# A change to a kernel

A Trainium2 kernel in Tile. Each change is traced through the code before it is run; then its result is given, and at the end why.

## The inputs

From the reference program:

~~~python
D_MODEL = 1024
BATCH = 1
SEQ = 256
DEPTH = 2
MEM_LEN = 256
DA_HEADS = 8
DA_HEAD_DIM = 64
DA_V_DIM = 2 * DA_HEAD_DIM
DA_WIDTH = DA_HEADS * DA_V_DIM
QK_WIDTH = DA_HEADS * 2 * DA_HEAD_DIM
LAMBDA_INIT_SCALE = 0.1
CONV_WIDTH = 512
CONV_K = 3
MEM_HEADS = 4
MEM_HEAD_DIM = 128
MEM_WIDTH = MEM_HEADS * MEM_HEAD_DIM
N_BRANCH = 3
ROPE_THETA = 10000.0
Q_BLOCK = 128
N_EXPERTS = 16
N_GROUPS = 4
EXPERTS_PER_GROUP = N_EXPERTS // N_GROUPS
TOP_K = 2
D_FF_EXPERT = 512
EXPERT_BLOCK = 128
LN_EPS = 1e-5
RMS_EPS = 1e-5
DEEPNORM_ALPHA = (2 * DEPTH) ** 0.25
DEEPNORM_BETA = (8 * DEPTH) ** -0.25
IN_SIZES = (QK_WIDTH, QK_WIDTH, DA_WIDTH, CONV_WIDTH, CONV_WIDTH, CONV_WIDTH, MEM_WIDTH, N_BRANCH * D_MODEL)
IN_COLS = sum(IN_SIZES)
IN_SPLITS = tuple(sum(IN_SIZES[:i + 1]) for i in range(len(IN_SIZES) - 1))
kernel_name = 'hybrid_diffattn_shortconv_memxattn_grouped_moe'
~~~

The reference program's inputs, by name, type and shape:

~~~text
x: float32 [1, 256, 1024]
mem: float32 [1, 256, 1024]
positions: int32 [1, 256]
w_in: float32 [2, 1024, 8192]
lambda_q1: float32 [2, 64]
lambda_k1: float32 [2, 64]
lambda_q2: float32 [2, 64]
lambda_k2: float32 [2, 64]
diff_subln_g: float32 [2, 128]
conv_w: float32 [2, 3, 512]
w_mem_kv: float32 [2, 1024, 1024]
w_br_attn: float32 [2, 1024, 1024]
w_br_conv: float32 [2, 512, 1024]
w_br_mem: float32 [2, 512, 1024]
w_out: float32 [2, 1024, 1024]
ln1_g: float32 [2, 1024]
ln1_b: float32 [2, 1024]
ln2_g: float32 [2, 1024]
ln2_b: float32 [2, 1024]
w_router: float32 [1024, 16]
router_bias: float32 [16]
w_exp_gate: float32 [2, 16, 1024, 512]
w_exp_up: float32 [2, 16, 1024, 512]
w_exp_down: float32 [2, 16, 512, 1024]
~~~

## The kernel

This version passes the check below. Parts that the changes do not touch are left out, as marked.

~~~python
import math
from contextlib import ExitStack, nullcontext
import numpy as np
import concourse.bass as bass
import concourse.tile as tile
from concourse import mybir
from concourse.bass import ds
from concourse._compat import with_exitstack
F32 = mybir.dt.float32
F32R = mybir.dt.float32r
BF = mybir.dt.bfloat16
I32 = mybir.dt.int32
AF = mybir.ActivationFunctionType
OP = mybir.AluOpType
AX = mybir.AxisListType
PE = mybir.EngineType.PE
D = 1024
S = 256
DEPTH = 2
H = 8
KD = D // 128
E = 16
EG = 4
CAP = 64
FF = 512
ALPHA = (2 * DEPTH) ** 0.25
EPS = 1e-5
NEG = -1.0e30
LAM = [0.8 - 0.6 * math.exp(-0.3 * l) for l in range(DEPTH)]
TWO_PI = 2.0 * math.pi
C1 = 6.28125
C2 = float(np.float32(math.floor((TWO_PI - C1) * 2 ** 20) / 2 ** 20))
C3 = float(np.float32(TWO_PI - C1 - C2))
MAGIC = 12582912.0
REV = (0, 0, 0, 1)
WARM = 20
WARM2 = 0
FILL = 20700
MTE = 14
IFE = 15
MAN = None
PU = 3
PG = 3
PH = 1
PA = 1
PC = 1
PD = 1
NU = 5
BETWEEN = 3
AHEAD = 8
MORE = 3
STEADY = 9
HL_BUFS = 6
S_BUFS = 12
X_BUFS = 3
L_BUFS = 15
@with_exitstack
def trunk(ctx: ExitStack, tc: tile.TileContext, x, mem, positions, w_in, lq1, lk1, lq2, lk2, subln, conv_w,
          w_kv, w_ba, w_bc, w_bm, w_out, ln1_g, ln1_b, ln2_g, ln2_b, w_router, r_bias, w_eg, w_eu, w_ed,
          cst, out):
    nc = tc.nc
    const = ctx.enter_context(tc.tile_pool(name="const", bufs=1))
    sb = ctx.enter_context(tc.tile_pool(name="sb", bufs=1))
    ps = ctx.enter_context(tc.tile_pool(name="ps", bufs=1, space=bass.MemoryType.PSUM))
    ctx.enter_context(tc.manual_schedule(engines={PE}))
    def bank(shape, tag="g", dtype=F32):
        return ps.tile(shape, dtype, name="ps_" + tag, tag=tag, bufs=4)
    def big(shape, dtype, name):
        return sb.tile(shape, dtype, name=name, tag="L", bufs=L_BUFS)
    def small(shape, dtype, name):
        return sb.tile(shape, dtype, name=name, tag="S", bufs=S_BUFS)
    def other(shape, dtype, name):
        return sb.tile(shape, dtype, name=name, tag="X", bufs=X_BUFS)
    def row_bcast(src, n):
        return bass.AP(tensor=src.tensor, offset=src.offset, ap=[[0, 128], [1, n]])
    def ws(w, c0):
        return [((slice(0, 8),), w[:, c0:c0 + 256].rearrange("(k p) n -> p k n", p=128))], (8, 256)
    def mv(w, r0, c0):
        return [((slice(0, 4),), w[r0:r0 + 512, c0:c0 + 512].rearrange("(k p) n -> p k n", p=128))], (4, 512)
    def part(w):
        return [mv(w, 0, 0), mv(w, 512, 0) + (True,)]
    def rows(w, r0):
        return [((slice(0, 2),), w[r0:r0 + 256, :].rearrange("(k p) n -> p k n", p=128))], (2, 1024)
    plan = []
    def plan_mem(l):
        plan.extend([ws(w_kv[l], 0), ws(w_kv[l], 256), mv(w_kv[l], 0, 512), mv(w_kv[l], 512, 512)])
    for l in range(DEPTH):
        wi = w_in[l]
        plan_mem(l)
        for p in range(4):
            plan += [ws(wi, p * 256), ws(wi, 1024 + p * 256)]
            if p % 2 == 0:
                c = 2048 + (p // 2) * 512
                plan += [mv(wi, 0, c), mv(wi, 512, c)]
        plan += [ws(wi, 4608), ws(wi, 4864)]
        for j in range(2):
            plan += [ws(wi, 4096 + j * 256), ws(wi, 3584 + j * 256), ws(wi, 3072 + j * 256)]
        for j in range(4):
            c = j * 256
            plan += [ws(wi, 5120 + i * 1024 + c) for i in range(3)]
            if 0 < j < 3:
                plan.append(rows(w_out[l], c - 256))
            plan.append(ws(w_ba[l], c))
            plan.append(([((slice(0, 4),), w_bc[l][:, c:c + 256].rearrange("(k p) n -> p k n", p=128)),
                          ((slice(4, 8),), w_bm[l][:, c:c + 256].rearrange("(k p) n -> p k n", p=128))],
                         (8, 256)))
        plan += [rows(w_out[l], 512), rows(w_out[l], 768)]
        plan += part(w_eg[l][0])
        for e in range(E):
            if e + 1 < E:
                plan += part(w_eu[l][e]) + part(w_eg[l][e + 1])
            if e + 2 == E:
                plan += part(w_eu[l][e + 1])
            plan += [mv(w_ed[l][e], 0, 0), mv(w_ed[l][e], 0, 512)]
    raws = {}
    state = {"fetched": 0, "taken": 0, "ahead": AHEAD}
    def fetch():
        i = state["fetched"]
        if i >= len(plan):
            return
        state["fetched"] = i + 1
        parts, (a, b) = plan[i][:2]
        t = sb.tile([128, a, b], F32, name="raw", tag="L", bufs=L_BUFS)
        for (sl,), src in parts:
            nc.sync.dma_start(t[:, sl, :], src)
        raws[i] = t
    def ahead(n=None):
        if n is not None:
            state["ahead"] = n
        while state["fetched"] < min(len(plan), state["taken"] + state["ahead"]):
            fetch()
    def after(ins):
        return tc.issue_after(ins.ins) if ins is not None else nullcontext()
    halves, ready = [], []
    def pump(n=1):
        while n > 0:
            if not halves:
                i = state["taken"]
                if i == len(plan):
                    return
                state["taken"] = i + 1
                raw = raws.pop(i)
                a, b = plan[i][1]
                for h in range(2):
                    if (a, b) == (8, 256):
                        halves.append((raw[:, :, h * 128:(h + 1) * 128], [128, 8, 128], False))
                    else:
                        halves.append((raw[:, h * (a // 2):(h + 1) * (a // 2), :], [128, a // 2, b],
                                       h == 1 and len(plan[i]) > 2))
            src, shape, _ = halves.pop(0)
            hi = sb.tile(shape, F32R, name="hi", tag="hi", bufs=HL_BUFS)
            lo = sb.tile(shape, F32R, name="lo", tag="lo", bufs=HL_BUFS)
            with after(state.get("act")):
                nc.scalar.activation(hi, src, AF.Copy)
            with after(state.get("dve")):
                nc.vector.tensor_tensor(lo, src, hi.bitcast(F32), op=OP.subtract)
            ready.append((hi, lo))
            n -= 1
            if halves and halves[0][2]:
                ready.append(halves.pop()[0])
            if not halves:
                ahead()
    def use():
        if not ready:
            pump()
        return ready.pop(0)
    def take():
        return use(), use()
    def split(hi, lo, src, scale=None):
        if scale is None:
            return (nc.scalar.activation(hi, src, AF.Copy),
                    nc.vector.tensor_tensor(lo, src, hi.bitcast(F32), op=OP.subtract))
        nc.scalar.activation(hi, src, AF.Copy, scale=scale)
        nc.vector.scalar_tensor_tensor(lo, src, scale, hi.bitcast(F32), op0=OP.mult, op1=OP.subtract)
    mm = nc.tensor.matmul
    def ws_block(dst, w, act, k0=0, n=8):
        (wh, wl), (ah, al) = w, act
        for k in range(n):
            mm(dst, wh[:, k0 + k, :], ah[:, k, :], start=(k == 0), stop=False)
            mm(dst, wh[:, k0 + k, :], al[:, k, :], start=False, stop=False)
        for k in range(n):
            mm(dst, wl[:, k0 + k, :], ah[:, k, :], start=False, stop=(k == n - 1))
    ones = const.tile([128, 128], F32, name="ones")
    jp = const.tile([128, 128], I32, name="jp")
    nc.gpsimd.iota(jp, pattern=[[1, 128]], base=0, channel_multiplier=-1)
    mts = {}
    def load_mem(l, eng):
        mt = big([128, 2, D], F32, "mt")
        for t in range(2):
            eng.dma_start(mt[:, t, :], mem[0, t * 128:(t + 1) * 128, :])
        mts[l] = mt
    load_mem(0, nc.sync)
    fetch()
    fetch()
    xt = big([128, 2, D], F32, "xt")
    for t in range(2):
        nc.sync.dma_start(xt[:, t, :], x[0, t * 128:(t + 1) * 128, :])
    ahead()
    posi = small([128, S], I32, "posi")
    nc.scalar.dma_start(posi, row_bcast(positions[0], S))
    cc = const.tile([128, 2], F32, name="cc")
    nc.scalar.dma_start(cc, cst)
    prow = small([62, 128], F32, "prow")
    r0 = 0
    for a, n in ((subln, DEPTH), (conv_w.rearrange("l i (b p) -> (l i b) p", p=128), 12 * DEPTH),
                 (ln1_g.rearrange("l (k p) -> (l k) p", p=128), KD * DEPTH),
                 (ln1_b.rearrange("l (k p) -> (l k) p", p=128), KD * DEPTH),
                 (lq1, 1), (lk1, 1), (lq2, 1), (lk2, 1)):
        src = a if n > 1 else bass.AP(tensor=a.tensor, offset=a.offset, ap=[[128, 1], [1, 128]])
        nc.gpsimd.dma_start(prow[r0:r0 + n, :], src)
        r0 += n
    wr_raw = small([128, KD, E], F32, "wr_raw")
    nc.gpsimd.dma_start(wr_raw, w_router.rearrange("(k p) e -> p k e", p=128))
    rb = const.tile([128, E], F32, name="rb")
    nc.gpsimd.dma_start(rb, row_bcast(r_bias, E))
    i64 = const.tile([128, CAP], F32, name="i64")
    nc.gpsimd.iota(i64, pattern=[[1, CAP]], base=1, channel_multiplier=0, allow_small_or_imprecise_dtypes=True)
    dec16 = const.tile([128, E], F32, name="dec16")
    nc.gpsimd.iota(dec16, pattern=[[-1, E]], base=E, channel_multiplier=0, allow_small_or_imprecise_dtypes=True)
    ident = const.tile([128, 128], F32, name="ident")
    nc.vector.tensor_scalar(ident, jp, 0.0, None, op0=OP.is_equal)
    identb = const.tile([128, 128], BF, name="identb")
    nc.vector.tensor_copy(identb, ident)
    before = const.tile([128, 128], BF, name="before")
    nc.vector.tensor_scalar(before, jp, 0.0, None, op0=OP.is_gt)
    cmask = const.tile([128, 128], F32, name="cmask")
    nc.vector.tensor_scalar(cmask, jp, 0.0, NEG, op0=OP.is_gt, op1=OP.mult)
    onesb = const.tile([128, 128], BF, name="onesb")
    nc.vector.memset(onesb, 1.0)
    nc.gpsimd.memset(ones, 1.0)
    mhalf = const.tile([128, 4], F32, name="mhalf")
    nc.gpsimd.memset(mhalf, -0.5)
    cmask2 = cmask[:, None, :].to_broadcast([128, 2, 128])
    def transposed(src):
        th, tl = big([128, KD, S], F32R, "th"), big([128, KD, S], F32R, "tl")
        for k in range(0, KD, 2):
            b = bank([128, 2, S])
            for a in range(2):
                for t in range(2):
                    nc.tensor.transpose(b[:, a, t * 128:(t + 1) * 128],
                                        src[:, t, (k + a) * 128:(k + a + 1) * 128], ident)
            state["last"] = split(th[:, k:k + 2, :], tl[:, k:k + 2, :], b)
        return th, tl
    def gain_shift(g, b):
        gb = big([128, 2, D], F32, "gb")
        nc.gpsimd.dma_start(gb[:, 0, :], row_bcast(g, D))
        nc.gpsimd.dma_start(gb[:, 1, :], row_bcast(b, D))
        return gb
    def rsqrt(v):
        nc.gpsimd.tensor_scalar(v, v, EPS, None, op0=OP.add)
        nc.gpsimd.tensor_tensor(v, v, mhalf[:, 0:1], op=OP.pow)
    def residual(xt, acc, st, t):
        sm = sb.tile([128, 2], F32, name="rsum", bufs=2)
        nm, rstd = st[:, 0, t:t + 1], st[:, 1, t:t + 1]
        for c in range(2):
            v = xt[:, t, c * 512:(c + 1) * 512]
            nc.vector.scalar_tensor_tensor(v, v, ALPHA, acc[c], op0=OP.mult, op1=OP.add, accum_out=sm[:, c:c + 1])
        nc.vector.tensor_scalar(nm, sm[:, 0:1], sm[:, 1:2], -1.0 / D, op0=OP.add, op1=OP.mult)
        sq = small([128, D], BF, "sqx")
        nc.scalar.activation(sq, xt[:, t, :], AF.Square, bias=nm, accum_out=rstd)
        nc.gpsimd.tensor_scalar(rstd, rstd, 1.0 / D, EPS, op0=OP.mult, op1=OP.add)
        nc.gpsimd.tensor_tensor(rstd, rstd, mhalf[:, 0:1], op=OP.pow)
    def normalise(dst, src, st, gb, t, step=D):
        nc.vector.scalar_tensor_tensor(dst[:, t, :], src[:, t, :], st[:, 0, t:t + 1], gb[:, 0, :],
                                       op0=OP.add, op1=OP.mult)
        for c in range(0, D, step):
            v, b = dst[:, t, c:c + step], gb[:, 1, c:c + step]
            nc.vector.scalar_tensor_tensor(v, v, st[:, 1, t:t + 1], b, op0=OP.mult, op1=OP.add)
    kv = {}
    def mem_units(l):
# ... lines 271 to 281 left out
        yield from mv_units(act, vm)
    def mv_units(act, dsts):
        ah, al = act
        b = [bank([128, 512]) for _ in range(2)]
# ... lines 286 to 302 left out
    for _ in range(NU):
# ... lines 304 to 306 left out
    for _ in units:
# ... lines 308 to 313 left out
    for name, quarter in (("sin", 0.0), ("cos", 0.25)):
# ... lines 315 to 329 left out
        tab = const.tile([128, S], F32, name=name)
# ... lines 331 to 338 left out
    def columns():
        b = bank([128, 62])
        nc.tensor.transpose(b, prow, ident[0:62, 0:62])
        pcol = const.tile([128, 62], F32, name="pcol")
        nc.vector.tensor_copy(pcol, b)
        lpr = const.tile([128, 2], F32, name="lpr")
# ... lines 345 to 348 left out
        for l in range(DEPTH):
            wg, wb = const.tile([128, KD, E], F32, name=f"wr{l}"), small([128, KD, E], F32, "wb")
# ... lines 351 to 355 left out
        par["subs"] = const.tile([128, DEPTH], F32, name="subs")
# ... lines 357 to 359 left out
    def sums(lpr, wbs):
        lexp = const.tile([128, 2, DEPTH], F32, name="lexp")
# ... lines 362 to 365 left out
        nlam = par["nlam"] = const.tile([128, DEPTH], F32, name="nlam")
# ... lines 367 to 370 left out
        mm(b, ones, wbs, start=True, stop=True)
        wsum = par["wsum"] = const.tile([128, DEPTH, E], F32, name="wsum")
        nc.scalar.activation(wsum, b[:, 0], AF.Copy)
        bw = par["bw"] = const.tile([128, DEPTH, E], F32, name="bw")
        nc.vector.tensor_tensor(bw, b[:, 1], rb[:, None, :].to_broadcast([128, DEPTH, E]), op=OP.add)
    def proj(l, xT, qk, vt, br, late2):
        def one():
            b = bank([128, 2, S])
            w = take()
            for i in range(2):
                ws_block(b[:, i, :], w[i], xT)
                yield 2600
            return b
# ... lines 384 to 423 left out
    def softmax_parts(b, width, scale, n=2):
        st = sb.tile([128, 3, 2], F32, name="smm", bufs=4)
        nc.vector.tensor_reduce(st[:, 0, :n], b, axis=AX.X, op=OP.max)
        nc.vector.tensor_scalar(st[:, 0, :n], st[:, 0, :n], -scale, None, op0=OP.mult)
        p = small([128, n, width], F32, "p")
        for c in range(n):
            nc.scalar.activation(p[:, c, :], b[:, c, :], AF.Exp, scale=scale, bias=st[:, 0, c:c + 1],
                                 accum_out=st[:, 1, c:c + 1])
        nc.vector.reciprocal(st[:, 2, :n], st[:, 1, :n])
        return p, st[:, 2, :]
    def attention(l, p, qk, vt, yT, fill, values):
# ... lines 435 to 437 left out
        for h in range(2):
            st = sb.tile([128, 3, 2, 2], F32, name="sm", bufs=4)
# ... lines 440 to 487 left out
        ss = sb.tile([128, 2, 2], F32, name="ss", bufs=2)
# ... lines 489 to 536 left out
    def mixers(l, xT, done):
# ... lines 538 to 540 left out
        def late():
            yT.extend([big([128, KD, S], F32R, "yh"), big([128, KD, S], F32R, "yl")])
        def late2():
            if "c" in br:
                return
            ch, cl = big([128, KD, S], F32R, "ch"), big([128, KD, S], F32R, "cl")
            br["c"] = ch[:, 0:4, :], cl[:, 0:4, :]
            br["m"] = ch[:, 4:8, :], cl[:, 4:8, :]
        gen = proj(l, xT, qk, vt, br, late2)
        def fill(ns):
            while ns > 0:
                try:
                    ns -= next(gen)
                except StopIteration:
                    return
        def values(i):
            while (i, "v") not in qk:
                next(gen)
# ... lines 559 to 573 left out
        for _ in gen:
            pass
        acc = None
# ... lines 577 to 631 left out
        return acc
    def turn(xt, t, copies):
        rT = []
        for k in range(0, KD, 4):
# ... lines 636 to 645 left out
    def scores(l, rT, lt, t):
        b = bank([E, 128])
        for k in range(KD):
            mm(b, wr[l][:, k, :], rT[k // 4][:, k % 4, :], start=(k == 0), stop=(k == KD - 1))
        return nc.scalar.activation(lt[:, t * 128:(t + 1) * 128], b, AF.Copy)
    def route(l, lt, st):
        def rt(shape, name, dtype=F32):
            return sb.tile(shape, dtype, name=name)
# ... lines 654 to 664 left out
        T = range(2)
# ... lines 666 to 669 left out
        oh = [rt(sh, f"oh{i}") for i in range(2)]
        def first_of_max(src, i, dst):
            v.tensor_reduce(mx[:, i, :], src, axis=AX.X, op=OP.max)
            for t in T:
                v.scalar_tensor_tensor(key[:, t], src[:, t], col(i, t), dec16, op0=OP.is_equal, op1=OP.mult)
            v.tensor_reduce(mx[:, 2 + i, :], key, axis=AX.X, op=OP.max)
            for t in T:
                v.tensor_scalar(dst[:, t], key[:, t], col(2 + i, t), None, op0=OP.is_equal)
# ... lines 678 to 692 left out
        slot = rt(sh, "slot")
        v.scalar_tensor_tensor(slot, b[:, 0:2, :], 1.0, asb, op0=OP.add, op1=OP.mult)
        warm(WARM2)
        yield slot
        cnti = rt([128, 1], "cnti", I32)
        v.tensor_reduce(cnti, b[:, 2, :], axis=AX.X, op=OP.max)
        g = nc.gpsimd
        w2, w1 = mx[:, 4, :], mx[:, 5, :]
        g.tensor_tensor(w2, mx[:, 1, :], mx[:, 0, :], op=OP.subtract)
        nc.scalar.activation(w2, w2, AF.Exp)
        g.tensor_scalar(w1, w2, 1.0, None, op0=OP.add)
        v.reciprocal(w1, w1)
        g.tensor_tensor(w2, w2, w1, op=OP.mult)
        gx, rem = rt(sh, "gx"), rt(sh, "rem")
        g.tensor_tensor(gw, oh[0], w1[:, :, None].to_broadcast(sh), op=OP.mult)
        g.tensor_tensor(rem, oh[1], w2[:, :, None].to_broadcast(sh), op=OP.mult)
        g.tensor_tensor(gw, gw, rem, op=OP.add)
        gp = rt([128, 2, E, 3], "gp", BF)
        g.tensor_copy(gp[:, :, :, 0], gw)
        g.tensor_tensor(rem, gw, gp[:, :, :, 0], op=OP.subtract)
        g.tensor_copy(gp[:, :, :, 1], rem)
        g.tensor_tensor(rem, rem, gp[:, :, :, 1], op=OP.subtract)
        g.tensor_copy(gp[:, :, :, 2], rem)
        g.tensor_scalar(gx, slot, CAP + 0.5, 1.0 / ALPHA, op0=OP.is_ge, op1=OP.mult)
        g.tensor_tensor(gx, gx, gw, op=OP.mult)
        yield gx, gp, cnti
    def overflow(l, xt, gx):
        xf = big([128, KD, S], F32, "xf")
        for k in range(0, KD, 2):
            b = bank([128, 2, S])
            for a in range(2):
                for t in range(2):
                    nc.tensor.transpose(b[:, a, t * 128:(t + 1) * 128],
                                        xt[:, t, (k + a) * 128:(k + a + 1) * 128], ident)
            nc.vector.tensor_copy(xf[:, k:k + 2, :], b)
        with tc.For_i(0, E, 1) as e:
            pr = []
            for w in (w_eg[l], w_eu[l]):
                b = [bank([128, FF]) for _ in range(2)]
                for k in range(KD):
                    wt = other([128, FF], F32, "wt")
                    nc.sync.dma_start(wt, w[ds(e, 1), k * 128:(k + 1) * 128, :].rearrange("o p n -> p (o n)"))
                    for t in range(2):
                        mm(b[t], xf[:, k, t * 128:(t + 1) * 128], wt, start=(k == 0), stop=(k == KD - 1))
                pr.append(b)
            hs = []
            for t in range(2):
                hx = other([128, FF], F32, "hx")
                nc.scalar.activation(hx, pr[0][t], AF.Silu)
                nc.vector.tensor_mul(hx, pr[1][t], hx)
                hs.append(hx)
            hT = big([128, 4, S], F32, "hTx")
            for t in range(2):
                b = bank([128, 4, 128])
                for f in range(4):
                    nc.tensor.transpose(b[:, f, :], hs[t][:, f * 128:(f + 1) * 128], ident)
                nc.vector.tensor_copy(hT[:, :, t * 128:(t + 1) * 128], b)
            for c in range(2):
                b = [bank([128, 512]) for _ in range(2)]
                for f in range(4):
                    wt = other([128, 512], F32, "wt")
                    nc.sync.dma_start(wt, w_ed[l][ds(e, 1), f * 128:(f + 1) * 128, c * 512:(c + 1) * 512]
                                      .rearrange("o p n -> p (o n)"))
                    for t in range(2):
                        mm(b[t], hT[:, f, t * 128:(t + 1) * 128], wt, start=(f == 0), stop=(f == 3))
                for t in range(2):
                    v = xt[:, t, c * 512:(c + 1) * 512]
                    nc.vector.scalar_tensor_tensor(v, b[t], gx[:, t, ds(e, 1)], v, op0=OP.mult, op1=OP.add)
    def warm(n):
        if n:
            b = bank([128, 4, 128])
            for _ in range(n):
                for i in range(4):
                    mm(b[:, i, :], identb, onesb, start=True, stop=True)
    def moe(l, xt, lt, st, gb):
        routing = route(l, lt, st)
        slot = next(routing)
        xh, xl = big([128, 2, D], F32R, "xh"), big([128, 2, D], F32R, "xl")
        for t in range(2):
            normalise(xt, xt, st, gb, t)
            nc.scalar.activation(xh[:, t, :], xt[:, t, :], AF.Copy)
            nc.vector.tensor_tensor(xl[:, t, :], xt[:, t, :], xh[:, t, :].bitcast(F32), op=OP.subtract)
        PF, XG, CT, GS = {}, {}, {}, {}
        def places(g):
            pf = small([128, 2, EG, CAP], F32R, "pf")
            ins = nc.vector.tensor_tensor(pf, i64[:, None, None, :].to_broadcast([128, 2, EG, CAP]),
                                          slot[:, :, g * EG:(g + 1) * EG, None].to_broadcast([128, 2, EG, CAP]),
                                          op=OP.is_equal)
            if g == 0:
                state["dve"] = ins
            PF[g] = pf
        def gather(g):
            h = [big([128, 4, EG, 2 * CAP], F32R, f"xg{i}") for i in range(2)]
            h.append(small([128, 2, EG, CAP], F32, "xgf"))
            XG[g] = h
            pf = PF[g]
            for k in range(KD):
                yield
                b = bank([128, 2, EG, CAP])
                for i, xs in enumerate((xh, xl)):
                    full = k >= KD - 2
                    for t in range(2):
                        mm(b[:, 0 if full else i], xs[:, t, k * 128:(k + 1) * 128], pf[:, t],
                           start=(t == 0 and not (full and i)), stop=(t == 1 and not (full and not i)))
                if full:
                    src, dst = b[:, 0], h[2][:, k - KD + 2]
                else:
                    src, dst = b, h[k // 4][:, k % 4].rearrange("p e (h s) -> p h e s", h=2)
                nc.scalar.activation(dst, src, AF.Copy)
        def scatter_maps(g):
            pd = small([128, 2 * EG, 2, CAP], BF, "pd")
            nc.scalar.activation(pd, PF[g].bitcast(F32).rearrange("p t e s -> p (t e) s")[:, :, None, :]
                                 .to_broadcast([128, 2 * EG, 2, CAP]), AF.Copy)
            yield
            b = bank([128, EG, 4])
            for e in range(EG):
                for t in range(2):
                    mm(b[:, e, 0:3], pd[:, t * EG + e], gp[:, t, g * EG + e, :], start=(t == 0), stop=(t == 1))
            gs = sb.tile([128, EG], F32, name="gs", bufs=2)
            nc.vector.tensor_reduce(gs, b[:, :, 0:3], axis=AX.X, op=OP.add)
            GS[g] = gs
            CT[g] = [small([128, 2, S], F32R, "ct") for _ in range(2)]
            for e in range(0, EG, 2):
                yield
                b = bank([128, 2, S])
                for i in range(2):
                    for t in range(2):
                        mm(b[:, i, t * 128:(t + 1) * 128], pd[:, t * EG + e + i], identb, start=True, stop=True)
                nc.scalar.activation(CT[g][e // 2], b, AF.Copy)
        def group(g):
            places(g)
            yield from gather(g)
            yield from scatter_maps(g)
            yield
        state["ahead"] = STEADY
        prep = group(0)
        next(prep)
        gx, gp, cnti = next(routing)
        next(routing, None)
        for _ in range(KD):
            next(prep)
        acc = [[bank([128, 512], "acc") for _ in range(2)] for _ in range(2)]
        def up(e, mids=None):
            b = bank([128, FF])
            xg = XG[e // EG]
            def one(n, w):
                for ww in w:
                    for kk in range(2):
                        mm(b, xg[n // 2][:, 2 * (n % 2) + kk, e % EG, :], ww[:, kk, :],
                           start=(n == 0 and kk == 0 and ww is w[0]), stop=(n == 2 and kk == 1 and ww is w[1]))
            one(0, use())
            one(1, use())
            w, plain = use(), use()
            for kk in range(2):
                mm(b[0:CAP], xg[2][:, kk, e % EG, :], plain[:, kk, :], start=False, stop=False)
            if mids:
                mids()
            one(2, w)
            return b
        def copied(b):
            r = small([CAP, FF], F32, "up")
            nc.scalar.activation(r, b[CAP:128], AF.Copy)
            return r
        def total(b, r):
            nc.vector.tensor_tensor(r, b[0:CAP], r, op=OP.add)
            return r
        def gated(e, u, g):
            nc.vector.scalar_tensor_tensor(g, u, GS[e // EG][0:CAP, e % EG:e % EG + 1], g,
                                           op0=OP.mult, op1=OP.mult)
            return g
        def hidden(gate):
            b = bank([128, 4, CAP])
            for f in range(4):
                nc.tensor.transpose(b[:, f, :], gate[:, f * 128:(f + 1) * 128], ident[0:CAP, 0:CAP])
            h = small([128, 4, 2 * CAP], F32R, "hT")
            split(h[:, :, 0:CAP], h[:, :, CAP:], b)
            return h
        def down(h, between):
            ys = []
            for c in range(2):
                b = bank([128, 512])
                for i in range(2):
                    w = use()
                    for ww in w:
                        for kk in range(2):
                            f = 2 * i + kk
                            mm(b, h[:, f, :], ww[:, kk, :], start=(f == 0 and ww is w[0]),
                               stop=(f == 3 and ww is w[1]))
                yh, yl = small([128, 512], F32R, "yh"), small([128, 512], F32R, "yl")
                split(yh, yl, b)
                ys.append((yh, yl))
                if c == 0:
                    between()
            return ys
        def combine(e, ys, cs=(0, 1)):
            ct = CT[e // EG][e % EG // 2]
            for t in range(2):
                for c in cs:
                    for i in range(2):
                        mm(acc[t][c], ct[:, e % 2, t * 128:(t + 1) * 128], ys[c][i],
                           start=(e == 0 and i == 0), stop=(e == E - 1 and i == 1))
        g = up(0)
        g = total(g, copied(g))
        state["act"] = state["dve"] = None
        for _ in prep:
            pass
        nc.scalar.activation(g, g, AF.Silu)
        pump(3)
        ctx2 = tc.manual_schedule(engines=MAN) if MAN else nullcontext()
        with ctx2:
            pend, u = None, None
            for e in range(E):
                if e + 1 < E:
                    u = up(e)
                    pump(PU)
                    u = total(u, copied(u))
                h = gated(e, u, g)
                if e % EG == 0 and e // EG + 1 < E // EG:
                    prep = group(e // EG + 1)
                if e % EG < 3:
                    for _ in range(4):
                        next(prep, None)
                if e == E - 5:
                    xt = big([128, 2, D], F32, "xt")
                    for t in range(2):
                        nc.vector.tensor_tensor(xt[:, t, :], xl[:, t, :].bitcast(F32), xh[:, t, :].bitcast(F32),
                                                op=OP.add)
                if e == E - 4 and l + 1 < DEPTH:
                    load_mem(l + 1, nc.gpsimd)
                if e == MTE and l + 1 < DEPTH:
                    mT[l + 1] = transposed(mts.pop(l + 1))
                hT = []
                if e + 1 < E:
                    def middle():
                        pump(PG)
                        hT.append(hidden(h))
                        pump(PH)
                    gb_ = up(e + 1, middle)
                    r = copied(gb_)
                    pump(PA)
                    g = total(gb_, r)
                    nc.scalar.activation(g, g, AF.Silu)
                else:
                    hT.append(hidden(h))
                if pend is not None:
                    combine(*pend)
                if e + 2 == E:
                    u = up(e + 1)
                    u = total(u, copied(u))
                pump(PC)
                pend = e, down(hT[0], lambda: pump(PD))
                if e == IFE:
                    most = nc.values_load(cnti[0:1, 0:1], min_val=0, max_val=S)
                    with tc.If(most > CAP):
                        overflow(l, xt, gx)
            for c in range(2):
                combine(*pend, (c,))
        return xt, acc
    for l in range(DEPTH):
        gb, rT, st = [], [], sb.tile([128, 2, 2], F32, name="lnst", bufs=2)
        lt = small([E, S], F32, "lt")
        def done(t, acc):
            if t == 0:
                gb.append(gain_shift(ln1_g[l], ln1_b[l]))
            if t == 2:
                rT.append(turn(xt, 0, REV[0:2]))
                return
            residual(xt, acc[t], st, t)
            if t == 1:
                scores(l, rT[0], lt, 0)
                rT.append(turn(xt, 1, REV[2:4]))
                state["act"] = scores(l, rT[1], lt, 1)
        mixers(l, xT, done)
        xt, acc = moe(l, xt, lt, st, gb[0])
        last = l + 1 == DEPTH
        gb, st = gain_shift(ln2_g[l], ln2_b[l]), sb.tile([128, 2, 2], F32, name="lnst", bufs=2)
        for t in range(2):
            residual(xt, acc[t], st, t)
        src, xt = xt, big([128, 2, D], F32, "xt")
        for t in range(2):
            normalise(xt, src, st, gb, t, 512 if last else D)
            if last:
                for c in range(2):
                    sl = slice(c * 512, (c + 1) * 512)
                    (nc.sync, nc.scalar)[c].dma_start(out[0, t * 128:(t + 1) * 128, sl], xt[:, t, sl])
        if not last:
            units = mem_units(l + 1)
            ns = 0
            while ns < FILL:
                ns += next(units)
            xT = transposed(xt)
            for _ in units:
                pass
_INS = ['x', 'mem', 'positions', 'w_in', 'lambda_q1', 'lambda_k1', 'lambda_q2', 'lambda_k2', 'diff_subln_g',
        'conv_w', 'w_mem_kv', 'w_br_attn', 'w_br_conv', 'w_br_mem', 'w_out', 'ln1_g', 'ln1_b', 'ln2_g', 'ln2_b',
        'w_router', 'router_bias', 'w_exp_gate', 'w_exp_up', 'w_exp_down']
def _consts():
    inv = (10000.0 ** (-np.arange(0, 64, 2, dtype=np.float64) / 64)).astype(np.float32)
    sign = np.where((np.arange(128) // 32) % 2 == 0, -1.0, 1.0).astype(np.float32)
    return np.stack([np.tile(inv, 4), sign], axis=1)
def kernel(**inputs):
    import concourse.bacc as bacc
    from concourse.bass_utils import run_bass_kernel_spmd
    nc = bacc.Bacc("TRN2", target_bir_lowering=False, num_devices=1)
    arrays, args = {}, []
    for name in _INS:
        a = np.ascontiguousarray(inputs[name])
        arrays["in_" + name] = a
        args.append(nc.dram_tensor("in_" + name, a.shape, mybir.dt.from_np(a.dtype), kind="ExternalInput").ap())
    arrays["consts"] = _consts()
    args.append(nc.dram_tensor("consts", arrays["consts"].shape, F32, kind="ExternalInput").ap())
    args.append(nc.dram_tensor("out_0", (1, S, D), F32, kind="ExternalOutput").ap())
    with tile.TileContext(nc) as tc:
        trunk(tc, *args)
    r = run_bass_kernel_spmd(nc, [arrays], core_ids=[0])
    return r.results[0]["out_0"]
~~~

## The check

Each version is built for the chip and then run in the instruction-level simulator with its race detector on. The run must end, and the outputs must be finite and agree with the reference within bounds. A version can fail by a data race, a semaphore race, a deadlock, NaN or inf, wrong values, a read of memory that it has not written, or a refusal by the build. The simulator fills memory that was never written with NaN and refuses most reads of bytes that still belong to an earlier tile. Tile gives a tile its slot at its first write; tiles of one tag take their slots in the order in which the code first writes them, while other ready work may be reordered; a deadlock over slots is found when the kernel is built.

## Change 1, to the kernel above

~~~diff
--- before.py
+++ after.py
@@ -36,15 +36,6 @@
 WARM = 20
 WARM2 = 0
 FILL = 20700
-MTE = 14
-IFE = 15
-MAN = None
-PU = 3
-PG = 3
-PH = 1
-PA = 1
-PC = 1
-PD = 1
 NU = 5
 BETWEEN = 3
 AHEAD = 8
@@ -77,8 +68,8 @@
         return [((slice(0, 8),), w[:, c0:c0 + 256].rearrange("(k p) n -> p k n", p=128))], (8, 256)
     def mv(w, r0, c0):
         return [((slice(0, 4),), w[r0:r0 + 512, c0:c0 + 512].rearrange("(k p) n -> p k n", p=128))], (4, 512)
-    def part(w):
-        return [mv(w, 0, 0), mv(w, 512, 0) + (True,)]
+    def proj_tiles(w, p):
+        return [mv(w[2 * p + i], r, 0) for r in (0, 512) for i in range(2)]
     def rows(w, r0):
         return [((slice(0, 2),), w[r0:r0 + 256, :].rearrange("(k p) n -> p k n", p=128))], (2, 1024)
     plan = []
@@ -105,13 +96,13 @@
                           ((slice(4, 8),), w_bm[l][:, c:c + 256].rearrange("(k p) n -> p k n", p=128))],
                          (8, 256)))
         plan += [rows(w_out[l], 512), rows(w_out[l], 768)]
-        plan += part(w_eg[l][0])
-        for e in range(E):
-            if e + 1 < E:
-                plan += part(w_eu[l][e]) + part(w_eg[l][e + 1])
-            if e + 2 == E:
-                plan += part(w_eu[l][e + 1])
-            plan += [mv(w_ed[l][e], 0, 0), mv(w_ed[l][e], 0, 512)]
+        plan += proj_tiles(w_eg[l], 0) + proj_tiles(w_eu[l], 0)
+        for p in range(E // 2):
+            if p + 1 < E // 2:
+                plan += proj_tiles(w_eg[l], p + 1)
+            plan += [mv(w_ed[l][2 * p + i], 0, c) for c in (0, 512) for i in range(2)]
+            if p + 1 < E // 2:
+                plan += proj_tiles(w_eu[l], p + 1)
     raws = {}
     state = {"fetched": 0, "taken": 0, "ahead": AHEAD}
     def fetch():
@@ -143,11 +134,10 @@
                 a, b = plan[i][1]
                 for h in range(2):
                     if (a, b) == (8, 256):
-                        halves.append((raw[:, :, h * 128:(h + 1) * 128], [128, 8, 128], False))
+                        halves.append((raw[:, :, h * 128:(h + 1) * 128], [128, 8, 128]))
                     else:
-                        halves.append((raw[:, h * (a // 2):(h + 1) * (a // 2), :], [128, a // 2, b],
-                                       h == 1 and len(plan[i]) > 2))
-            src, shape, _ = halves.pop(0)
+                        halves.append((raw[:, h * (a // 2):(h + 1) * (a // 2), :], [128, a // 2, b]))
+            src, shape = halves.pop(0)
             hi = sb.tile(shape, F32R, name="hi", tag="hi", bufs=HL_BUFS)
             lo = sb.tile(shape, F32R, name="lo", tag="lo", bufs=HL_BUFS)
             with after(state.get("act")):
@@ -156,10 +146,14 @@
                 nc.vector.tensor_tensor(lo, src, hi.bitcast(F32), op=OP.subtract)
             ready.append((hi, lo))
             n -= 1
-            if halves and halves[0][2]:
-                ready.append(halves.pop()[0])
             if not halves:
                 ahead()
+    def whole():
+        assert not halves and not ready
+        i = state["taken"]
+        state["taken"] = i + 1
+        ahead()
+        return raws.pop(i)
     def use():
         if not ready:
             pump()
@@ -782,43 +776,41 @@
                 state["dve"] = ins
             PF[g] = pf
         def gather(g):
-            h = [big([128, 4, EG, 2 * CAP], F32R, f"xg{i}") for i in range(2)]
-            h.append(small([128, 2, EG, CAP], F32, "xgf"))
-            XG[g] = h
+            xg = XG[g] = big([128, KD, EG * CAP], F32, "xg")
             pf = PF[g]
-            for k in range(KD):
-                yield
-                b = bank([128, 2, EG, CAP])
-                for i, xs in enumerate((xh, xl)):
-                    full = k >= KD - 2
-                    for t in range(2):
-                        mm(b[:, 0 if full else i], xs[:, t, k * 128:(k + 1) * 128], pf[:, t],
-                           start=(t == 0 and not (full and i)), stop=(t == 1 and not (full and not i)))
-                if full:
-                    src, dst = b[:, 0], h[2][:, k - KD + 2]
+            for k in range(0, KD, 2):
+                b = bank([128, 2, EG * CAP])
+                for a in range(2):
+                    yield
+                    for i, xs in enumerate((xh, xl)):
+                        for t in range(2):
+                            mm(b[:, a], xs[:, t, (k + a) * 128:(k + a + 1) * 128], pf[:, t],
+                               start=(i == 0 and t == 0), stop=(i == 1 and t == 1))
+                if k % 4:
+                    nc.vector.tensor_copy(xg[:, k:k + 2], b)
                 else:
-                    src, dst = b, h[k // 4][:, k % 4].rearrange("p e (h s) -> p h e s", h=2)
-                nc.scalar.activation(dst, src, AF.Copy)
+                    nc.scalar.activation(xg[:, k:k + 2], b, AF.Copy)
         def scatter_maps(g):
-            pd = small([128, 2 * EG, 2, CAP], BF, "pd")
-            nc.scalar.activation(pd, PF[g].bitcast(F32).rearrange("p t e s -> p (t e) s")[:, :, None, :]
-                                 .to_broadcast([128, 2 * EG, 2, CAP]), AF.Copy)
+            pd = small([128, 2, 2, 2 * CAP], BF, "pd")
+            nc.scalar.activation(pd, PF[g].bitcast(F32).rearrange("p t (i e) s -> p t i (e s)", i=2), AF.Copy)
             yield
-            b = bank([128, EG, 4])
-            for e in range(EG):
+            b = bank([128, 2, 2, 4])
+            for i in range(2):
                 for t in range(2):
-                    mm(b[:, e, 0:3], pd[:, t * EG + e], gp[:, t, g * EG + e, :], start=(t == 0), stop=(t == 1))
-            gs = sb.tile([128, EG], F32, name="gs", bufs=2)
-            nc.vector.tensor_reduce(gs, b[:, :, 0:3], axis=AX.X, op=OP.add)
+                    e = g * EG + 2 * i
+                    mm(b[:, i, :, 0:3], pd[:, t, i], gp[:, t, e:e + 2, :], start=(t == 0), stop=(t == 1))
+            gs = sb.tile([128, 2], F32, name="gs", bufs=2)
+            for j in range(2):
+                r = slice(j * CAP, (j + 1) * CAP)
+                nc.vector.tensor_reduce(gs[r], b[r, :, j, 0:3], axis=AX.X, op=OP.add)
             GS[g] = gs
-            CT[g] = [small([128, 2, S], F32R, "ct") for _ in range(2)]
-            for e in range(0, EG, 2):
-                yield
-                b = bank([128, 2, S])
-                for i in range(2):
-                    for t in range(2):
-                        mm(b[:, i, t * 128:(t + 1) * 128], pd[:, t * EG + e + i], identb, start=True, stop=True)
-                nc.scalar.activation(CT[g][e // 2], b, AF.Copy)
+            yield
+            b = bank([128, 2, S])
+            for i in range(2):
+                for t in range(2):
+                    mm(b[:, i, t * 128:(t + 1) * 128], pd[:, t, i], identb, start=True, stop=True)
+            CT[g] = small([128, 2, S], F32R, "ct")
+            nc.scalar.activation(CT[g], b, AF.Copy)
         def group(g):
             places(g)
             yield from gather(g)
@@ -832,121 +824,95 @@
         for _ in range(KD):
             next(prep)
         acc = [[bank([128, 512], "acc") for _ in range(2)] for _ in range(2)]
-        def up(e, mids=None):
+        state["act"] = state["dve"] = None
+        both = (slice(0, CAP), slice(CAP, 2 * CAP))
+        def project(p, mid=None):
             b = bank([128, FF])
-            xg = XG[e // EG]
-            def one(n, w):
-                for ww in w:
-                    for kk in range(2):
-                        mm(b, xg[n // 2][:, 2 * (n % 2) + kk, e % EG, :], ww[:, kk, :],
-                           start=(n == 0 and kk == 0 and ww is w[0]), stop=(n == 2 and kk == 1 and ww is w[1]))
-            one(0, use())
-            one(1, use())
-            w, plain = use(), use()
-            for kk in range(2):
-                mm(b[0:CAP], xg[2][:, kk, e % EG, :], plain[:, kk, :], start=False, stop=False)
-            if mids:
-                mids()
-            one(2, w)
+            xg, c = XG[p // 2], (p % 2) * 2 * CAP
+            for h in range(2):
+                w = whole(), whole()
+                for kk in range(4):
+                    k = 4 * h + kk
+                    for i in range(2):
+                        mm(b[both[i]], xg[:, k, c + i * CAP:c + (i + 1) * CAP], w[i][:, kk, :],
+                           start=(k == 0), stop=(k == KD - 1))
+                if h == 0 and mid:
+                    mid()
             return b
-        def copied(b):
-            r = small([CAP, FF], F32, "up")
-            nc.scalar.activation(r, b[CAP:128], AF.Copy)
+        def silu(b):
+            r = small([128, FF], F32, "gate")
+            nc.scalar.activation(r, b, AF.Silu)
             return r
-        def total(b, r):
-            nc.vector.tensor_tensor(r, b[0:CAP], r, op=OP.add)
-            return r
-        def gated(e, u, g):
-            nc.vector.scalar_tensor_tensor(g, u, GS[e // EG][0:CAP, e % EG:e % EG + 1], g,
-                                           op0=OP.mult, op1=OP.mult)
+        def gated(p, u, g):
+            nc.vector.scalar_tensor_tensor(g, u, GS[p // 2][:, p % 2:p % 2 + 1], g, op0=OP.mult, op1=OP.mult)
             return g
-        def hidden(gate):
-            b = bank([128, 4, CAP])
+        def hidden(h):
+            b = bank([128, 4, 128])
             for f in range(4):
-                nc.tensor.transpose(b[:, f, :], gate[:, f * 128:(f + 1) * 128], ident[0:CAP, 0:CAP])
-            h = small([128, 4, 2 * CAP], F32R, "hT")
-            split(h[:, :, 0:CAP], h[:, :, CAP:], b)
-            return h
-        def down(h, between):
+                nc.tensor.transpose(b[:, f, :], h[:, f * 128:(f + 1) * 128], ident)
+            hT = small([128, 4, 128], F32, "hT")
+            nc.scalar.activation(hT[:, 0:2], b[:, 0:2], AF.Copy)
+            nc.vector.tensor_copy(hT[:, 2:4], b[:, 2:4])
+            return hT
+        def down(h):
             ys = []
             for c in range(2):
                 b = bank([128, 512])
-                for i in range(2):
-                    w = use()
-                    for ww in w:
-                        for kk in range(2):
-                            f = 2 * i + kk
-                            mm(b, h[:, f, :], ww[:, kk, :], start=(f == 0 and ww is w[0]),
-                               stop=(f == 3 and ww is w[1]))
+                w = whole(), whole()
+                for f in range(4):
+                    for i in range(2):
+                        mm(b[both[i]], h[:, f, both[i]], w[i][:, f, :], start=(f == 0), stop=(f == 3))
                 yh, yl = small([128, 512], F32R, "yh"), small([128, 512], F32R, "yl")
                 split(yh, yl, b)
                 ys.append((yh, yl))
-                if c == 0:
-                    between()
             return ys
-        def combine(e, ys, cs=(0, 1)):
-            ct = CT[e // EG][e % EG // 2]
+        def combine(p, ys, cs=(0, 1)):
+            ct = CT[p // 2]
             for t in range(2):
                 for c in cs:
                     for i in range(2):
-                        mm(acc[t][c], ct[:, e % 2, t * 128:(t + 1) * 128], ys[c][i],
-                           start=(e == 0 and i == 0), stop=(e == E - 1 and i == 1))
-        g = up(0)
-        g = total(g, copied(g))
-        state["act"] = state["dve"] = None
-        for _ in prep:
-            pass
-        nc.scalar.activation(g, g, AF.Silu)
-        pump(3)
-        ctx2 = tc.manual_schedule(engines=MAN) if MAN else nullcontext()
-        with ctx2:
-            pend, u = None, None
-            for e in range(E):
-                if e + 1 < E:
-                    u = up(e)
-                    pump(PU)
-                    u = total(u, copied(u))
-                h = gated(e, u, g)
-                if e % EG == 0 and e // EG + 1 < E // EG:
-                    prep = group(e // EG + 1)
-                if e % EG < 3:
-                    for _ in range(4):
-                        next(prep, None)
-                if e == E - 5:
-                    xt = big([128, 2, D], F32, "xt")
-                    for t in range(2):
-                        nc.vector.tensor_tensor(xt[:, t, :], xl[:, t, :].bitcast(F32), xh[:, t, :].bitcast(F32),
-                                                op=OP.add)
-                if e == E - 4 and l + 1 < DEPTH:
+                        mm(acc[t][c], ct[:, p % 2, t * 128:(t + 1) * 128], ys[c][i],
+                           start=(p == 0 and i == 0), stop=(p == E // 2 - 1 and i == 1))
+        def steps(n):
+            for _ in range(n):
+                next(prep, None)
+        last = E // 2 - 1
+        g = silu(project(0))
+        steps(8)
+        u = project(0)
+        pend = None
+        for p in range(last + 1):
+            h = gated(p, u, g)
+            if p % 2 == 0 and p // 2 + 1 < E // EG:
+                prep = group(p // 2 + 1)
+            if p == last - 1:
+                xt = big([128, 2, D], F32, "xt")
+                for t in range(2):
+                    nc.vector.tensor_tensor(xt[:, t, :], xl[:, t, :].bitcast(F32), xh[:, t, :].bitcast(F32),
+                                            op=OP.add)
+                if l + 1 < DEPTH:
                     load_mem(l + 1, nc.gpsimd)
-                if e == MTE and l + 1 < DEPTH:
+            hT = []
+            if p < last:
+                steps(2)
+                g = silu(project(p + 1, lambda: hT.append(hidden(h))))
+            else:
+                if l + 1 < DEPTH:
                     mT[l + 1] = transposed(mts.pop(l + 1))
-                hT = []
-                if e + 1 < E:
-                    def middle():
-                        pump(PG)
-                        hT.append(hidden(h))
-                        pump(PH)
-                    gb_ = up(e + 1, middle)
-                    r = copied(gb_)
-                    pump(PA)
-                    g = total(gb_, r)
-                    nc.scalar.activation(g, g, AF.Silu)
-                else:
-                    hT.append(hidden(h))
-                if pend is not None:
-                    combine(*pend)
-                if e + 2 == E:
-                    u = up(e + 1)
-                    u = total(u, copied(u))
-                pump(PC)
-                pend = e, down(hT[0], lambda: pump(PD))
-                if e == IFE:
-                    most = nc.values_load(cnti[0:1, 0:1], min_val=0, max_val=S)
-                    with tc.If(most > CAP):
-                        overflow(l, xt, gx)
-            for c in range(2):
-                combine(*pend, (c,))
+                hT.append(hidden(h))
+            if pend is not None:
+                combine(*pend)
+            steps(2)
+            pend = p, down(hT[0])
+            steps(2)
+            if p < last:
+                u = project(p + 1)
+            else:
+                most = nc.values_load(cnti[0:1, 0:1], min_val=0, max_val=S)
+                with tc.If(most > CAP):
+                    overflow(l, xt, gx)
+        for c in range(2):
+            combine(*pend, (c,))
         return xt, acc
     for l in range(DEPTH):
         gb, rT, st = [], [], sb.tile([128, 2, 2], F32, name="lnst", bufs=2)
~~~

### Trace

**Step 1. Hunks.**
- The constants `MTE, IFE, MAN, PU...PD` go; the new text has no use of them.
- `part` becomes `proj_tiles`: four `mv` pieces per pair, ordered row half, then expert.
- The plan in the MoE section becomes gate and up for pair 0, then per pair gate(p+1), down(p), up(p+1).
- `pump` loses the third tuple field and the plain half. `whole()` hands out a raw F32 tile in tag "L".
- `gather` writes one `xg` `[128, 8, 256]` F32 in tag "L", through a PSUM bank held over two yields.
- `scatter_maps` works on expert pairs: `pd`, `gs` `[128, 2]`, one `ct` tile.
- `up/copied/total` become `project/silu`. `hidden`, `down` and `combine` work on pairs, with two column halves of one bank.
- The main loop runs over 8 pairs, and `steps(n)` advances the next group's generator.

**Step 2. Does the plan order match consumption?**
The prologue runs `project(0)` for gate, then `project(0)` for up. Each takes `w = whole(), whole()` for h=0 and h=1: expert 0 rows 0, expert 1 rows 0, then rows 512. This is `for r in (0, 512) for i in range(2)`. In the loop, p takes gate(p+1), then `down` takes c=0 for experts 0 and 1 and c=512 for both, then up(p+1). The plan has the same order, and at p=7 only down remains. Counts per layer are 8 + 7·12 + 4 = 96 pieces on both sides, so the order closes.

**Step 3. Can the assertion in `whole` fire?**
`assert not halves and not ready` needs all split halves consumed before `moe`. The callers in `mixers` are partly left out, so this is not judged. Inside `moe` nothing calls `pump` or `use` any more, so no later `whole` is disturbed.

**Step 4. Are the new matmuls legal?**
`xg[:, k, c + i*64 : ...]` is F32 `[128, 64]` and `w[i][:, kk, :]` is F32 `[128, 512]`. The output `b[both[i]]` is 64 partitions by 512 fp32, exactly one bank. It starts at partition 0 or 64. Both halves use `start=(k == 0)`. The Trainium skill's PSUM page says the start flag clears bits over the bank times the quadrants written. Quadrants 0-1 and 2-3 are disjoint, so neither accumulation loses its bits. `down` has the same structure with contraction over 128. This closes.

**Step 5. Does `scatter_maps` handle flags and partitions properly?**
For i=0 the accumulation over t ends before i=1 starts in the same bank. The start of i=1 clears bits only; data stays, and nothing adds to i=0 again. `gs[r]` reduces `b[r, :, j, 0:3]`, of shape `[64, 2, 3]`, into `[64, 2]`. Rows 0-63 take expert j=0 and rows 64-127 take j=1, matching `pd`'s `(e s)` columns. This closes.

**Step 6. Can the bank held across yields deadlock tag "g" (4 slots)?**
In `gather`, `b` is first written after the first yield and copied after the second. While a gather bank is held, the loop writes at most two other "g" banks between two calls of `steps`: `project` and `hidden`, or the two of `down`. With the held bank that is three of four, so PE order always reaches the second half. `combine` uses "acc". This closes.

**Step 7. Space and slots of tag "L".**
`xg` is 8·256·4 = 8192 bytes, equal to a raw tile and to the old `xg` pieces. Live during a middle pair: 9 prefetched raws, `xh`, `xl`, two `xg`, which is 13 of 15. Later fetches wait for earlier readers, mostly matmuls. At p=6, `xt` and `mt` join while `xg[2]` has gone. No cycle appears. "S" tiles are at most 2048 bytes per partition, as before.

**Step 8. Is `XG[0]` finished before `project(0)`?**
`gather` has eight yields, one before each k. Call n of `next` stops at yield n:
- call 1: `places`, stop before k=0;
- call 2: matmuls k=0;
- call 3: matmuls k=1, copy `xg[:, 0:2]`;
- call 5: copy `xg[:, 2:4]`;
- call 7: copy `xg[:, 4:6]`, stop before k=6;
- call 8: matmuls k=6, stop before k=7;
- call 9: matmuls k=7, copy `xg[:, 6:8]`, then `pd`, stop.

Before the first `project(0)` there are `next(prep)` and `for _ in range(KD): next(prep)`, nine calls. Group 0 is complete. `steps(8)` then runs out the scatter maps, so `GS[0]` and `CT[0]` exist before `gated` and `combine`.

**Step 9. Is `XG[1]` finished before `project(2)`?**
At p=0, `prep = group(1)`. Calls follow: `steps(2)` before `project(1)`, giving 2; `steps(2)` before `down`, giving 4; `steps(2)` after `down`, giving 6. `u = project(1)` reads `XG[0]`. At p=1 no new group is made, and `steps(2)` gives 8. Next is `g = silu(project(p + 1, ...))`, that is `project(2)`, with `XG[2 // 2] = XG[1]`.

After 8 calls only `xg[:, 0:6]` has been written. Call 9, which would issue the k=7 matmuls and `nc.vector.tensor_copy(xg[:, k:k + 2], b)` for k=6, comes after `combine`, in the next `steps(2)`. The callback `mid` only runs `hidden(h)` and advances nothing.

**Step 10. What does `project(2)` read?**
With h=0 it reads k=0..3, all written. With h=1 it reads k=4, 5, written, then k=6 and 7 at `xg[:, k, c + i * CAP : ...]`, c=0. Those are bytes 6144-8191 of the slot in each partition, without a write in this tile. The writer is traced later, so dependency tracking cannot put it ahead; it would rather order the write after this read. PE is also in manual order, so the k=7 gather matmuls cannot move forward. The slot came from tag "L", used earlier by raws, `th/tl` and others; those bytes still belong to an earlier tile or were never written.

**Step 11. Does the same happen later?**
Groups 2 and 3 repeat the count: 6 calls at the even pair, 2 more at the odd pair before `project`. The up projection of pair 2 comes after 12 calls and is fine. `GS[1]` and `CT[1]` are ready too.

**Step 12. Remaining places.**
`xt` at p=6 is rebuilt from `xl + xh` after all gathers end at p=5, and both inputs were written whole before the first gather. The `If` comes after the last `down`, with `acc` holding four other banks. `PF[g].bitcast(F32)` is read into `pd` while live.

**Step 13. Weighing.**
The premature read in `project(2)` is fixed by trace order and holds on every schedule. No build refusal, race or slot cycle is established in the printed lines; the assertion rests on unseen lines. The forecast is a refused read of bytes of `xg[:, 6:8]` that this tile has not written, before any output comparison.

Verdict before the run: it reads memory that it has not written, or goes out of bounds (chance of passing: 3 in 100).

### Result

The version read memory that it had not written, or went out of bounds.

~~~text
RuntimeError: Attempt to read data for sbuf tensor xg_3824 (id: 447) accessed memory that's potentially conflicting with
  - raw_3430 (line 114, id: 403)
~~~

## Trying a fix

Steps 9 and 10 found it: `project(2)` follows eight calls, one too few. The refused read of `xg_3824` meets bytes that are still `raw_3430`'s. A repair must supply call 9 before every odd pair's gate projection; one changed `steps` count also serves groups 2 and 3.

~~~diff
--- before.py
+++ after.py
@@ -895,5 +895,5 @@
             hT = []
             if p < last:
-                steps(2)
+                steps(3)
                 g = silu(project(p + 1, lambda: hT.append(hidden(h))))
             else:
~~~

The even pair now makes 3 + 2 + 2 = 7 calls, and the odd pair's three bring 10 before `project`, so call 9 has copied `xg[:, 6:8]`. Every in-loop batch ends with no gather bank half written. `pd` comes earlier: about ten of twelve "S" slots are live. `CT` still follows at call 11, before its first `combine`. The remaining risk is a later fault that the refusal hid, or a slot deadlock from the changed order, with tag "L" near its 15 slots. Chance of passing: 87 in 100.

The patched version passed the check.

The pass bears out the cause: ten calls instead of eight now precede the gate projection of the next group's first pair. By the count call 9 is the one that it needs; nine calls alone were not run. It says nothing of the assertion's left-out callers beyond this run, and the patched version was not run on a chip. The patch cures the fault by moving the writes ahead of the read. It moves more than one generator step: in each of groups 1 to 3, calls 3, 5, 7 and 9 to 11 come one batch earlier than before. By count, `steps(3)` on either side of `down` would also supply call 9; neither was tried.

## Why change 1 failed

A piece must be written by code traced before the code that reads it: this rests on the code and the message, since dependencies follow the traced order. Before the change, `for _ in range(4)` ran for the first three experts of a group, so twelve calls did all of the generator's work before the next group's first `up`. A chip would be harmed too (not run): its matmuls would multiply stale weight bytes.

The trace in hindsight. The forecast was right, and by the real cause. Step 9 decided it.

Step 1 is false in "two column halves of one bank": `b[both[i]]` takes partitions 0-63 and 64-127, as step 4 has it. Step 10 is false in "Those are bytes 6144-8191": with c=0 and two experts the reads cover 6144-6655 and 7168-7679. Step 7 is false in "13 of 15": the pair taken by `w = whole(), whole()` adds two raws, giving 15 of 15.

Step 3 rested on left-out lines; the patched version keeps the assertion and passes, so that doubt is settled. The slot doubts of steps 6 and 7 are settled for the schedules of both change 1 and the patched version, since a deadlock over slots is found when the kernel is built and both were built; in the patched version each batch of the loop ends with no gather bank half written. Step 10 left the earlier owner open; the message names a raw tile.

To carry over. When a change feeds a producer generator by counted `next` calls, count the calls up to the first consumer of each group, not just the first, and compare with the call that writes the last piece which that consumer reads.
